# A change to a kernel

A Trainium2 kernel in Tile. Each change is traced through the code before it is run; then its result is given, and at the end why.

## The inputs

From the reference program:

~~~python
D_MODEL = 2048
BATCH = 1
SEQ = 512
DEPTH = 2
CHUNK = 64
N_META = 16
D_A = D_MODEL // 2
CONV_WIDTH = 31
H_B = 8
DH_B = D_MODEL // (2 * H_B)
D_C = D_MODEL // 8
H_IDX = 16
D_IDX = 64
TOPK_MAX = 256
Q_BLOCK = 128
N_BUCKETS = 32
MAX_DISTANCE = 128
D_MIX_EVEN = D_A + H_B * DH_B
EVEN_SPLITS = (D_A, D_A, D_A, H_B * DH_B, D_C, H_B * DH_B, H_IDX * D_IDX, D_IDX, H_IDX)
P_EVEN = sum(EVEN_SPLITS)
H_C = 16
DK_C = D_MODEL // H_C
DV_C = D_MODEL // H_C
D_REC = H_C * DK_C
N_EVEN = (DEPTH + 1) // 2
N_ODD = DEPTH // 2
RMS_EPS = 1e-6
LN_EPS = 1e-5
NEG_INF = -1e30
kernel_name = 'chunk_causal_hybrid_conv_dsa_hgrn2'
_drawn_inputs = setup_inputs
def setup_inputs(seed: int = 0) -> dict:
    key = jax.random.key(seed)
    ks = jax.random.split(key, 20)
    nrm = lambda k, shape, s: jax.random.normal(k, shape, jnp.float32) * s
    return {
        'x': nrm(ks[0], (BATCH, SEQ, D_MODEL), 1.0),
        'meta_tokens': nrm(ks[1], (N_META, D_MODEL), 1.0),
        'norm_gain': 1.0 + nrm(ks[2], (DEPTH, D_MODEL), 0.02),
        'final_norm_gain': 1.0 + nrm(ks[3], (D_MODEL,), 0.02),
        'rel_bias_table': nrm(ks[4], (N_BUCKETS, H_B), 0.5),
        'w_in_even': nrm(ks[5], (N_EVEN, D_MODEL, P_EVEN), D_MODEL ** -0.5),
        'conv_w': nrm(ks[6], (N_EVEN, CONV_WIDTH, D_A), CONV_WIDTH ** -0.5),
        'conv_b': nrm(ks[7], (N_EVEN, D_A), 0.01),
        'conv_ln_gain': 1.0 + nrm(ks[8], (N_EVEN, D_A), 0.02),
        'conv_ln_bias': nrm(ks[9], (N_EVEN, D_A), 0.01),
        'kv_norm_gain': 1.0 + nrm(ks[10], (N_EVEN, D_C), 0.02),
        'w_uk': nrm(ks[11], (N_EVEN, H_B, D_C, DH_B), D_C ** -0.5),
        'w_uv': nrm(ks[12], (N_EVEN, H_B, D_C, DH_B), D_C ** -0.5),
        'w_out_even': nrm(ks[13], (N_EVEN, D_MIX_EVEN, D_MODEL), D_MIX_EVEN ** -0.5),
        'w_in_odd': nrm(ks[14], (N_ODD, D_MODEL, 4 * D_REC), D_MODEL ** -0.5),
        'lb_logits': nrm(ks[15], (DEPTH, D_REC), 0.1),
        'rec_norm_gain': 1.0 + nrm(ks[16], (N_ODD, D_REC), 0.02),
        'w_out_odd': nrm(ks[17], (N_ODD, D_REC, D_MODEL), D_REC ** -0.5),
    }
def setup_inputs(seed=0):
    import zlib
    import numpy as np
    out = dict(_drawn_inputs(seed))
    spreads = {}
    factors = {'norm_gain': 2.893,
     'final_norm_gain': 8.64,
     'conv_b': 8.0,
     'conv_ln_gain': 31.73,
     'conv_ln_bias': 58.231,
     'kv_norm_gain': 8.0,
     'lb_logits': 8.0,
     'rec_norm_gain': 25.773}
    for name, (base, spread) in spreads.items():
        noise = np.random.default_rng([zlib.crc32(name.encode()), seed]).standard_normal(out[name].shape)
        drawn = base * np.exp(spread * noise) if base else spread * noise
        out[name] = __import__('jax').numpy.asarray(drawn.astype(out[name].dtype))
    for name, factor in factors.items():
        out[name] = (out[name] * factor).astype(out[name].dtype)
    return out
~~~

## The kernel

This version passes the check below. Parts that the changes do not touch are left out, as marked.

~~~python
import math
from contextlib import ExitStack
import numpy as np
import concourse.bass as bass
import concourse.bass_isa as bass_isa
import concourse.tile as tile
from concourse import mybir
from concourse._compat import with_exitstack
F32 = mybir.dt.float32
F32R = mybir.dt.float32r
F16 = mybir.dt.float16
U8 = mybir.dt.uint8
# ... lines 13 to 15 left out
OP = mybir.AluOpType
AX = mybir.AxisListType.X
SEQ = 512
NM = 16
T = SEQ + NM
HT = T // 2
D = 2048
KT = D // 128
HB = 8
NB = 4
TOPK = 128
CW = 31
# ... lines 28 to 33 left out
BOFF = 527
LEVELS = (1, 2, 4, 8, 16, 32, 64)
KS, QS = 2.0 ** 14, 1.0
EROLE = {"gt": "em", "gb": "em", "qh": "em", "rstd": "em", "u": "em",
         "z": "ec", "acc": "ec", "sq": "ec",
# ... lines 39 to 45 stand in the diff
V_CW = 48
V_CB = V_CW + 8 * CW
V_LG = V_CB + 8
V_LB = V_LG + 8
V_KV = V_LB + 8
# ... lines 51 to 54 left out
S_KW, S_QI, S_C, S_GLU, S_GQ, S_GA = 0, 3, 1, 11, 27, 43
# ... lines 56 to 58 left out
S_OO = S_G + 16
NS = S_OO + 16
@with_exitstack
def trunk_kernel(ctx: ExitStack, tc: tile.TileContext, x: bass.AP, w: bass.AP, wukv: bass.AP,
# ... lines 63 to 65 left out
    V, S, G, P, Q = nc.vector, nc.scalar, nc.gpsimd, nc.tensor, nc.sync
    def band(level):
        return tc.high_priority(level * 1000000)
    WGT, EVAC, SIDE, CONV = 5, 4, 3, 2
    consts = ctx.enter_context(tc.tile_pool(name="consts", bufs=1, side="left"))
    wpool = ctx.enter_context(tc.tile_pool(name="wpool", bufs=3, side="left"))
    main_ps = ctx.enter_context(tc.tile_pool(name="main_ps", bufs=3, space=bass.MemoryType.PSUM))
    side_ps = ctx.enter_context(tc.tile_pool(name="side_ps", bufs=3, space=bass.MemoryType.PSUM))
    dram = ctx.enter_context(tc.tile_pool(name="dram", bufs=1, space=bass.MemoryType.DRAM))
    def cst(shape, dt, name):
        return consts.tile(shape, dt, name=name, bufs=1)
    def ps1():
        return side_ps.tile([128, 512], F32, name="s1", bufs=4)
    def pso():
        return side_ps.tile([128, 512], F32, name="po", bufs=1)
# ... lines 81 to 84 left out
    Q.dma_start(vec, vecs)
    ident = cst([128, 128], F32, "ident")
    Q.dma_start(ident, ident_in)
# ... lines 88 to 95 left out
    ones_a = ones_of(1.0 / 1024, "ones_a")
    ones_h = cst([128, 128], F32R, "ones_h")
    S.activation(ones_h, ones_c, AF.Copy, scale=2.0)
# ... lines 99 to 102 left out
    eps_l = cst([128, 1], F32, "eps_l")
    V.memset(eps_l, LN_EPS)
# ... lines 105 to 107 left out
    for n in [512] * 10 + [264, 264, 512] * 6:
        P.matmul(warm[:, :n], warm_in[:, :128], warm_in[:, :n], start=True, stop=True)
# ... lines 110 to 117 left out
        V.tensor_scalar(u, total.bitcast(I32), 24, 23, op0=OP.logical_shift_right, op1=OP.logical_shift_left)
# ... lines 119 to 128 left out
    with band(WGT + 1):
        for i, (at, n) in enumerate(((V_G0, 16), (V_G1, 16), (V_LG, 8), (V_LB, 8), (V_KV, 2), (V_RG, 16))):
            V.tensor_reduce(vabs[:, i:i + 1], vec[:, at:at + n], axis=AX, op=OP.max, apply_absolute_value=True)
        V.memset(vabs[:, 6:], 0.0)
        all_sum(vmax, vabs, bass_isa.ReduceOp.absmax)
        V.tensor_tensor(vmax, vmax, vmax, op=OP.mult)
# ... lines 135 to 138 left out
        for i, at in enumerate((V_G0, V_G1)):
            V.tensor_scalar(gains[:, i, :], vec[:, at:at + 16], xscale[i][0], None, op0=OP.mult)
    stat = cst([128, 3, 16], F32, "stat")
    with band(WGT + 1):
        V.memset(stat, 0.0)
    with band(CONV):
        V.tensor_scalar(vec[:, V_CW:V_CB], vec[:, V_CW:V_CB], 0.5, None, op0=OP.mult)
    def load_raw(s, pieces=1):
        w32 = wpool.tile([128, 2048], F32, name="w32", bufs=3)
        n = 2048 // pieces
        for i in range(pieces):
            queued["Q"] = Q.dma_start(w32[:, i * n:(i + 1) * n], w[s, :, i * n:(i + 1) * n])
        return w32
    def square_sum(src, ss):
        junk = wpool.tile([128, 2048], BF16, name="junk", bufs=1)
        S.activation(junk[:, :src.shape[-1]], src, AF.Square, accum_out=ss)
# ... lines 155 to 160 left out
        V.tensor_scalar(inv, u, back, None, op0=OP.add)
        return sc.bitcast(F32), inv.bitcast(F32)
    def split_weights(src, sc):
        hi = wpool.tile([128, 1024], F16, name="wh", bufs=5)
        lo = wpool.tile([128, 1024], F16, name="wl", bufs=5)
        queued["S"] = S.activation(hi, src, AF.Identity, scale=sc)
        V.scalar_tensor_tensor(lo, src, sc, hi, op0=OP.mult, op1=OP.subtract)
        return hi, lo
    def behind(name):
        return tc.issue_after(queued[name].ins) if name in queued else ExitStack()
    def load(s, back, keep=None, known=None):
        w32 = load_raw(s)
        if known is None:
            ss = wpool.tile([128, 1], F32, name="ss", bufs=4)
            with behind("S"):
                square_sum(w32, ss)
            total = wpool.tile([128, 1], F32, name="tot", bufs=4) if keep is None else keep
            all_sum(total, ss)
            known = scales(total, back)
# ... lines 180 to 190 stand in the diff
        parts = [(p[:, :sl.stop - sl.start], sl) for p, sl in parts]
        with band(WGT):
            hi, lo, inv = load(s, back, keep, known)
        for n, half in enumerate(order):
            for o, sl in parts:
                for k in range(8):
                    kt = half * 8 + k
                    xh, xl = X[kt]
                    ws = slice(k * 128, k * 128 + 128)
                    if xh.shape[-1] == SEQ:
# ... lines 201 to 207 stand in the diff
        for w32, m, ring in todo:
            ring = [r or bank for r in ring]
            parts = [(r(), sl) for r, sl in zip(ring, columns(True))]
            jobs.append((w32, m, [(p[:, :sl.stop - sl.start], sl) for p, sl in parts]))
            with band(WGT):
# ... lines 213 to 216 left out
        for k in range(KT):
            for w32, m, parts in jobs:
                for o, sl in parts:
                    queued["P"] = P.matmul(o[:m], w32[:, k * 128:k * 128 + m], X[k][:, sl],
                                           start=k == 0, stop=k == KT - 1)
        return [parts for w32, m, parts in jobs]
    def put(dst, parts, inv):
        o = T - dst.shape[-1]
        for p, sl in parts:
            S.activation(dst[:, sl.start - o:sl.stop - o], p[:dst.shape[0]], AF.Identity, scale=inv)
    def evac(dst, parts, rstd):
        o = T - dst.shape[-1]
        for p, sl in parts:
            V.tensor_tensor(dst[:, sl.start - o:sl.stop - o], p[:dst.shape[0]], rstd[:dst.shape[0], sl],
                            op=OP.mult)
    def split_rounded(pool, src):
        xh = pool.tile([128, T], F32R, name="ch", bufs=2)
        xl = pool.tile([128, T], F32R, name="cl", bufs=2)
        S.activation(xh, src, AF.Identity)
        V.tensor_tensor(xl, src, xh.bitcast(F32), op=OP.subtract)
        return xh, xl
    def split(pair, src, scale):
        xh, xl = pair[:, 0, :], pair[:, 1, :]
        S.activation(xh, src, AF.Identity, scale=scale)
        V.scalar_tensor_tensor(xl, src, scale, xh, op0=OP.mult, op1=OP.subtract)
        return xh, xl
    def mean_bcast(ones, src, tmp, n=T, ring=(None, None)):
        pieces = []
        step = HT if n == T else n
        for o in range(0, n, step):
            p = (ring[len(pieces)] or ps1)()
            for j, s in enumerate(src):
                P.matmul(p[:, :step], ones, s[:, o:o + step], start=j == 0, stop=j == len(src) - 1)
            pieces.append((p[:, :step], slice(o, o + step)))
        return pieces
    def rstd_from(pieces, dst, eps, tmp=None):
        for p, sl in pieces:
            S.activation(dst[:, sl], p, AF.Ln, bias=eps)
            done = S.activation(dst[:, sl], dst[:, sl], AF.Exp, scale=-0.5)
            if tmp is not None:
                t = tmp[:, sl]
                S.activation(t, dst[:, sl], AF.Square)
                V.scalar_tensor_tensor(t, p, eps, t, op0=OP.add, op1=OP.mult)
                S.activation(t, t, AF.Identity, scale=-0.5, bias=c15)
                V.tensor_tensor(dst[:, sl], dst[:, sl], t, op=OP.mult)
        return done
    bdram = dram.tile([HB, 16, BL], F32, name="bdram")
    mbd = dram.tile([HB, 128, T], F32, name="mbd")
# ... lines 265 to 267 left out
    def sum_steps(sa, sb, d, first=0):
        k1, k2 = slice(first, first + 1024), slice(1024 - first, 2048 - first)
        a1, a2, b1, b2 = w[sa, :, k1], w[sa, :, k2], w[sb, :, k1], w[sb, :, k2]
        return [[(d[0], b1, 0), (d[2], a1, 0)], [(d[0], b2, 1), (d[2], b1, 1)], [(d[1], d[0], 0)],
                [(d[1], a1, 1)], [(d[3], d[1], 0)], [(d[3], a2, 1)]]
    def waves(first, sums, at=0):
        steps = [sum_steps(first + 2 * p, first + 2 * p + 1, d, at) for p, d in enumerate(sums)]
        return [t for h in range(len(sums) + 5) for p in range(len(sums)) if 0 <= h - p < 6 for t in steps[p][h - p]]
    def send(todo, n, name="G"):
        with band(CONV), behind(name):
            for _ in range(min(n, len(todo))):
                dst, src, add = todo.pop(0)
                G.dma_start(dst, src, accum_op=OP.add if add else OP.bypass)
    xp = ctx.enter_context(tc.tile_pool(name="xp", bufs=KT, side="left"))
    r1 = tc.tile_pool(name="r1", bufs=2, side="left")
    E = r1.__enter__()
    ev = ExitStack()
    epools = {"es": E, "ek": E}
    def et(shape, dt, name, bufs):
        return epools[EROLE.get(name, "es")].tile(shape, dt, name=name, bufs=bufs)
    for role in ("ec", "ei", "em"):
        epools[role] = ev.enter_context(tc.tile_pool(name=role, bufs=2, side="right"))
# ... lines 290 to 294 left out
    with band(WGT + 1):
        for k in range(KT):
            shape, name, bufs = STAGE[k]
# ... lines 298 to 308 left out
    with band(EVAC):
        for k in range(KT):
# ... lines 311 to 314 left out
            else:
                sq = et([128, T], F32, "sq", 3)
# ... lines 317 to 321 left out
    with band(WGT):
        for k in range(KT):
            t = et([128, T], F32, "sq", 3)
            V.tensor_tensor(t, xin[k], rstd0, op=OP.mult)
            X0.append(split(xp.tile([128, 2, T], F16, name="x", bufs=KT), t, gains[:, 0, k:k + 1]))
# ... lines 327 to 330 left out
    def wk(t):
        return NM + 128 * (t + 1)
# ... lines 333 to 337 left out
    wiT = et([128, NB, NM], F32, "wiT", 1)
    with band(SIDE):
# ... lines 340 to 348 left out
        kih = epools["ei"].tile([128, T], F32R, name="kih", bufs=1)
        kil = epools["ei"].tile([128, T], F32R, name="kil", bufs=1)
# ... lines 351 to 358 left out
    for j in range(2):
        c = et([128, T], F32, "gb", 2)
        with band(EVAC):
            evac(c, cps[j], rstd0)
        with band(SIDE):
            sq = et([128, T], F32, "sq", 3)
            S.activation(sq, c, AF.Square)
        cn.append(c)
        csq.append(sq)
    with band(SIDE):
# ... lines 369 to 371 left out
        V.tensor_copy(msk1[:, 0, 0:128:2], ident[:, 0:128:2])
# ... lines 373 to 375 left out
        for o in range(0, BL, 352):
# ... lines 377 to 379 left out
            p = ps1()
            P.matmul(p[:HB, :352], rt, oh[:32, :352], start=True, stop=True)
            S.activation(brow[:HB, :352], p[:HB, :352], AF.Copy)
            G.dma_start(bdram[:, :, o:o + 352], brow[:HB, None, :352].to_broadcast([HB, 16, 352]))
    CX = []
    with band(SIDE):
        rc = et([128, T], F32, "acc", 2)
        rstd_from(mean_bcast(ones_c, csq, None), rc, eps_r, et([128, T], F32, "sq", 3))
        for j in range(2):
            V.scalar_tensor_tensor(cn[j], cn[j], col(V_KV + j), rc, op0=OP.mult, op1=OP.mult)
            CX.append(split_rounded(E, cn[j]))
    blocks = [(0, NM)] + [(NM + 128 * b, 128) for b in range(NB)]
    def keys_values(pr):
        with band(WGT):
            w32 = wpool.tile([128, 2048], F32, name="w32", bufs=3)[:, :1024]
            Q.dma_start(w32, wukv[pr])
            hi = E.tile([128, 1024], F32R, name="uh", bufs=1)
            lo = E.tile([128, 1024], F32R, name="ul", bufs=1)
            S.activation(hi, w32, AF.Copy)
            V.tensor_tensor(lo, w32, hi.bitcast(F32), op=OP.subtract)
            ss = wpool.tile([128, 1], F32, name="ss", bufs=4)
            square_sum(w32[:, 512:], ss)
            all_sum(stat[:, 2, pr:pr + 1], ss)
        Ks = []
        for hh in range(2):
            Kh = et([128, T], F32, "Kh", 3)
            for half in range(2):
                sl = slice(half * HT, half * HT + HT)
                p = ps1()
                n = 0
                for k in range(2):
                    ws = slice((2 * hh + k) * 128, (2 * hh + k + 1) * 128)
                    for a, b in ((hi, 0), (hi, 1), (lo, 0)):
                        P.matmul(p[:, :HT], a[:, ws], CX[k][b][:, sl], start=n == 0, stop=n == 5)
                        n += 1
                S.activation(Kh[:, sl], p[:, :HT], AF.Copy, scale=128.0 ** -0.5)
            Ks.append(Kh)
        Vs = [et([128, 5, 128], F32, "Vt", 3) for _ in range(2)]
        for Vh in Vs:
            G.memset(Vh[:, 0, :], 0.0)
        for i, (s0, ns) in enumerate(blocks):
            p = ps1()
            n = 0
            for k in range(2):
                ws = slice(512 + k * 256, 512 + (k + 1) * 256)
                for a, b in ((hi, 0), (hi, 1), (lo, 0)):
                    P.matmul(p[:ns, :256], CX[k][b][:, s0:s0 + ns], a[:, ws], start=n == 0, stop=n == 5)
                    n += 1
            for hh in range(2):
                S.activation(Vs[hh][:ns, i, :], p[:ns, hh * 128:(hh + 1) * 128], AF.Copy)
        return Ks, Vs
    M = []
    for t in range(NB):
        m = et([128, wk(t)], F32, f"mask{t}", 1)
        with band(SIDE):
            G.memset(m, 0.0)
            G.memset(m[:64, wk(t) - 64:], NEG)
        M.append(m)
    def scores(j):
        ps, inv = stripe(S_QI + j, X0, back0, wide=False)
        send(later, 2)
        qab = E.tile([128, 2 * SEQ], F32R, name=("uh", "ul")[j % 2], bufs=1)
        qa, qb = qab[:, :SEQ], qab[:, SEQ:]
        ql = wide(F32R)[:, :SEQ]
        lo, up = slice(0, 64), slice(64, 128)
        with band(EVAC):
            for q, hi, lw, hf, other in ((qa, qa, ql, lo, up), (qb, ql, qb, up, lo)):
                S.activation(hi[hf], ps[0][0][hf], AF.Identity, scale=inv[hf])
# ... lines 448 to 468 stand in the diff
                m8 = et([128, 8], F32, "m8", 2)
                V.max(m8, M[t])
                V.match_replace(M[t], m8, M[t], TAKEN)
            V.tensor_scalar(M[t], M[t], -2e38, NEG, op0=OP.is_gt, op1=OP.mult)
            V.memset(M[t][:64, wk(t) - 64:], NEG)
    Z = []
    def glu(i):
        ps, inv = stripe(S_GLU + 2 * i, X0, half0)
        g = et([128, T], F32, "gt", 3)
        with band(EVAC):
            for p, sl in ps:
                S.activation(g[:, sl], p, AF.Tanh, scale=inv)
# ... lines 481 to 490 left out
        eng = V
        with band(CONV):
            eng.tensor_scalar(z, u[:, :T], col(V_CW + i * CW), col(V_CB + i), op0=OP.mult, op1=OP.add)
            for j in range(1, CW):
                eng.scalar_tensor_tensor(z, u[:, j:j + T], col(V_CW + i * CW + j), z,
                                         op0=OP.mult, op1=OP.add)
        Z.append(z)
    def gate(s, dst, keep=None, known=None):
        ps, inv = stripe(s, X0, back0, keep=keep, known=known)
        a = et([128, T], F32, "gt", 3)
        with band(EVAC):
            put(a, ps, inv)
            S.activation(dst, a, AF.Tanh, scale=0.5)
# ... lines 504 to 514 stand in the diff
            L = e
            st = et([128, 4], F32, "st", 3)
            parts = ((0, W),) if W <= 512 else ((0, HT), (HT, W))
            for i, (s0, s1) in enumerate(parts):
                p = ps1()
                P.matmul(p[:nq, :s1 - s0], qh[:, q0:q0 + nq], Kh[:, s0:s1], start=True, stop=True)
                V.tensor_tensor_reduce(L[:nq, s0:s1], p[:nq, :s1 - s0], e[:nq, s0:s1], -1.0,
                                       st[:nq, i - 1:i] if i else BIG, OP.add, OP.min,
                                       st[:nq, i:i + 1])
            i = len(parts) - 1
            S.activation(L[:nq, :W], L[:nq, :W], AF.Exp, bias=st[:nq, i:i + 1], scale=-1.0,
                         accum_out=st[:nq, 2:3])
# ... lines 527 to 560 stand in the diff
                kv.append(keys_values(h // 2))
        gb = et([128, T], F32, "gb", 2)
        gate(S_GQ + 2 * h, gb, stat[:, 1, h:h + 1])
        aside(True)
        ps, inv = stripe(S_GQ + 2 * h + 1, X0, back0)
        aside(True)
# ... lines 567 to 574 stand in the diff
    gasum = gaq[:, 3, :].bitcast(F32)
    seen = []
    left = [(S_GA + i, n) for i in range(8) for n in range(2)] + [(S_OE + i, n) for i in range(4) for n in range(2)]
    def foreseen(sl, src):
        with band(EVAC):
# ... lines 580 to 583 left out
    def foresee():
        with band(CONV), behind("S"):
            while seen:
                square_sum(*seen.pop(0))
            if left:
                s, n = left.pop(0)
                raw = wide()[:, :1024]
                S.dma_start(raw, w[s, :, 1024 * n:1024 * (n + 1)])
                seen.append((raw, gas[:, 23 - len(left):24 - len(left)]))
        if len(left) == 7:
            foreseen(slice(0, 8), gas[:, :16].rearrange("p (a b) -> p a b", b=2))
            V.tensor_scalar(gaq[:, 2, :8], gaq[:, 0, :8], back0, None, op0=OP.add)
    def aside(late):
# ... lines 597 to 623 stand in the diff
            for i in range(3):
                V.tensor_reduce(sums[:, i:i + 1], stat[:, i, :], axis=AX, op=OP.add)
            c = [sums[:, i:i + 1] for i in range(8)]
            sq = [vmax[:, i:i + 1] for i in range(6)]
            V.tensor_scalar(c[3], sq[2], 2048.0, None, op0=OP.mult)
            V.scalar_tensor_tensor(c[3], sq[3], 2.0, c[3], op0=OP.mult, op1=OP.add)
            V.tensor_tensor(c[3], c[3], c[0], op=OP.mult)
            V.scalar_tensor_tensor(c[4], c[2], 256.0, sq[4], op0=OP.mult, op1=OP.mult)
            V.tensor_tensor(c[4], c[4], c[1], op=OP.mult)
            V.tensor_tensor(c[3], c[3], c[4], op=OP.add)
            V.scalar_tensor_tensor(c[5], c[3], 16 * 2049.0, sq[0], op0=OP.mult, op1=OP.mult)
            mscale, mback = scale_from(c[5], "mx")
            V.tensor_scalar(c[6], mscale, 0.25, None, op0=OP.mult)
            V.tensor_scalar(c[7], mscale, 0.5, None, op0=OP.mult)
        return c[6], c[7], mback
    later = waves(S_OE, esum, 1024)
# ... lines 640 to 647 stand in the diff
    foreseen(slice(8, 10), gas[:, 16:].rearrange("p (a b) -> p a b", b=4))
    gasc, gainv = gaq[:, 1, :].bitcast(F32), gaq[:, 2, :].bitcast(F32)
    mxq = mix_scale()
    t1, t2 = slice(0, HT), slice(HT, T)
    XA = [None] * 8
    PA, PB, PC, PD = ([None] * 8 for _ in range(4))
    def stage(i):
        if i == 7:
            XA[i] = MB[0]
            return
        shape, dt, name, bufs = (([128, CW - 1 + T], F32, "u", 2), ([128, T], F32R, "kih", 1),
                                 ([128, T], F32R, "kil", 1))[(0, 0, 1, 2, 0, 0, 1)[i]]
        XA[i] = et(shape, dt, name, bufs)[:, :T].bitcast(F32)
        with band(SIDE), behind("B6" if i < 4 else "B7"):
            G.dma_start(XA[i], mbd[i])
    whole, parts = [], []
    def form(half=False):
        if half:
            return parts.pop(0)
        if not whole:
            return xp.tile([128, 2, T], F16, name="x", bufs=KT)
        return whole.pop(0)()
    def slot(name, shape, bufs, dt=F32):
        def get():
            t = et(shape, dt, name, bufs)
            if len(shape) > 2:
# ... lines 674 to 676 left out
    def attention_form(i):
        x = XA[i]
        with band(SIDE):
            V.tensor_tensor(x[:, t2], x[:, t1], x[:, t2], op=OP.subtract)
            if i % 2 == 0:
                pairs_of.append(wide().bitcast(F16).rearrange("p (c a b) -> p c a b", c=2, a=2))
            PA[i] = split(pairs_of[-1][:, i % 2], x, mxq[1])
    def mixed_forms(i):
        x, z = XA[i], MA[i]
        with band(SIDE):
            PB[i] = split(form(), z, mxq[0])
            V.scalar_tensor_tensor(z[:, t2], x[:, t2], 2.0, z[:, t2], op0=OP.mult, op1=OP.add)
            V.scalar_tensor_tensor(x[:, t1], x[:, t1], 2.0, z[:, t2], op0=OP.mult, op1=OP.subtract)
            V.tensor_tensor(z[:, t1], z[:, t1], z[:, t2], op=OP.subtract)
            PC[i] = split(form(), z, mxq[0])
            if not parts:
                last = xp.tile([128, 2, T], F16, name="x", bufs=KT).rearrange("p a b -> p (a b)")
                parts.extend(last[:, c * T:(c + 1) * T].rearrange("p (a b) -> p a b", a=2) for c in range(2))
            PD[i] = split(form(True), x[:, t1], mxq[0])
    pairs_of = []
    whole.extend(slot(n, [128, T], 2, F32R) for n in ("ch", "ch", "cl", "cl"))
    KV = [slot("Kh", [128, T], 3), slot("Vt", [128, 5, 128], 3)]
    whole.extend(KV * 2)
    whole.extend([slot("L", [128, T], 5)] * 4 + [slot("pt", [128, 5, 128], 2)] * 2 + KV)
    for name in ("uh", "ul"):
        u = E.tile([128, 1024], F32R, name=name, bufs=1).bitcast(F16)
        parts.extend(u[:, c * T:(c + 1) * T].rearrange("p (a b) -> p a b", a=2) for c in range(3))
    MA = []
    for i in range(8):
        ga = et([128, T], F32, "gb", 2)
        gate(S_GA + i, ga, known=(gasc[:, i:i + 1], gainv[:, i:i + 1]))
        for n in ((0, 1, 2, 3), (4,), (5,), (), (), (), (6,), (7,))[i]:
            stage(n)
        if i < 6:
            attention_form(i)
        with band(SIDE):
            z = Z[i]
            V.tensor_tensor(z, z, rz, op=OP.mult)
            S.activation(z, z, AF.Identity, scale=col(V_LG + i), bias=col(V_LB + i))
            th = et([128, T], F32, "gt", 3)
            S.activation(th, z, AF.Tanh, scale=0.5)
            V.scalar_tensor_tensor(z, th, 1.0, z, op0=OP.add, op1=OP.mult)
            V.tensor_tensor(z, z, ga, op=OP.mult)
        MA.append(z)
# ... lines 721 to 726 stand in the diff
    up = tc.tile_pool(name="up", bufs=2, side="right", reuse_waits="tile")
    U = up.__enter__()
    rstd1 = r2p.tile([128, T], F32, name="rstd1", bufs=1)
    back1 = xscale[1][1]
# ... lines 731 to 734 left out
    def early_load(s):
        for o in (0, 1024):
            raw = ht([128, 1024], F32, "gw", 2)
            S.dma_start(raw, w[s, :, o:o + 1024])
            raws.append(raw)
    H1 = []
    HIN = []
    def residual0(name="h1", bufs=12):
        hin = U.tile([128, T], F32, name=name, bufs=bufs)
        G.dma_start(hin, x[len(HIN)])
        HIN.append(hin)
    with band(EVAC), behind("B7"):
        residual0("h0", 2)
        residual0("h0", 2)
# ... lines 749 to 751 left out
        residual0("h2", 2)
        residual0("h2", 2)
    spare = []
    def half_load(src):
        if not spare:
            t = wpool.tile([128, 2048], F32, name="w32", bufs=3)
            spare.extend((t[:, 1024:], t[:, :1024]))
        t = spare.pop()
        Q.dma_start(t, src)
        return t
    def product(p, ws, xs, start=True, stop=True, resume=True):
        hi, lo = ws
        for k in range(8):
            sl = slice(k * 128, k * 128 + 128)
            xh, xl = xs[k]
            for i, (wt, xt) in enumerate(((hi, xh), (hi, xl), (lo, xh))):
                P.matmul(p, wt[:, sl], xt, start=start and k == i == 0, stop=stop and k == 7 and i == 2,
                         skip_group_check=stop and not start and resume)
    def cut(X, sl):
        return [(xh[:, sl], xl[:, sl]) for xh, xl in X]
    def add(dst, p, scale):
        V.scalar_tensor_tensor(dst, p, scale, dst, op0=OP.mult, op1=OP.add)
    def first_square(n):
        nonlocal done
        if n == 0:
            done = S.activation(acc1, HIN[n], AF.Square)
        else:
            sq = U.tile([128, T], F32, name="sq1", bufs=2)
            done = S.activation(sq, HIN[n], AF.Square)
            V.tensor_tensor(acc1, acc1, sq, op=OP.add)
        S.dma_start(h1d[n], HIN[n])
    def fourth(src):
        t = U.tile([128, 1024], F32, name="w4", bufs=4)
        Q.dma_start(t, src)
        return t
    def pair_begin(p):
        w11, w12, w22 = w[S_OE + 2 * p, :, 1024:], w[S_OE + 2 * p, :, :1024], w[S_OE + 2 * p + 1, :, :1024]
        with band(WGT):
            w11, s1 = half_load(w11), half_load(esum[p][0])
# ... lines 791 to 796 left out
            else:
                w12, w22 = fourth(w12), fourth(w22)
                ss = wpool.tile([128, 4], F32, name="ss4", bufs=2)
                with behind("S"):
                    for i, v in enumerate((w11, s1, w12, w22)):
# ... lines 802 to 808 left out
    def pair_corner(p, raw, scale, ring):
        sc, inv, ninv = scale
        with band(WGT):
            w11, s1 = split_weights(raw[0], sc), split_weights(raw[1], sc)
# ... lines 813 to 828 left out
    def pair_rest(p, raw, scale, banks, following):
# ... lines 830 to 833 left out
        with band(WGT):
            vs = [half_load(v) if p < 2 or i in (0, 2, 3) else v
                  for i, v in enumerate((d[1], raw[2], d[2], d[3], raw[3]))]
            s2, w12, s3 = [split_weights(v, sc) for v in vs[:3]]
        nxt = pair_begin(following) if following < 8 else None
        with band(WGT):
            s4, w22 = [split_weights(v, sc) for v in vs[3:]]
        for bank_, wt, xs, first, dst, scl in ((b, s2, u2, True, ha[:, t2], ninv), (a, w12, x21, False, ha[:, t1], inv),
                                               (b, s3, z3, False, hb[:, t2], inv), (c, s4, x22, False, ha[:, t2], inv),
                                               (b, w22, z4, False, hb[:, t1], inv)):
# ... lines 844 to 875 left out
    with band(WGT):
        for n in range(KT):
            t = U.tile([128, 1024], F32, name="w4", bufs=4)[:, :T]
            V.tensor_tensor(t, H1[n], rstd1, op=OP.mult)
            X1.append(split(xp.tile([128, 2, T], F16, name="x", bufs=KT), t, gains[:, 1, n:n + 1]))
# ... lines 881 to 883 left out
    def ht(shape, dt, name, bufs=1):
        return hp.tile(shape, dt, name=name, bufs=bufs)
# ... lines 886 to 888 left out
        V.tensor_tensor(lmx, l0, l1, op=OP.max)
        loglb = ht([128, 16], F32, "loglb")
        log1m = ht([128, 16], F32, "log1m")
        V.tensor_tensor(loglb, l1, lmx, op=OP.subtract)
        V.tensor_tensor(log1m, l0, lmx, op=OP.subtract)
# ... lines 894 to 897 left out
        V.tensor_tensor(le0, le0, le1, op=OP.add)
        S.activation(le0, le0, AF.Ln)
        V.tensor_tensor(loglb, loglb, le0, op=OP.subtract)
        V.tensor_tensor(log1m, log1m, le0, op=OP.subtract)
# ... lines 902 to 917 left out
        S.activation(hi, src, AF.Copy, scale=scale)
        V.scalar_tensor_tensor(lo, src, scale, hi, op0=OP.mult, op1=OP.subtract)
    def pairs(out, kh, kl, qh, ql):
        P.matmul(out, kh, qh, start=True, stop=False)
        P.matmul(out, kh, ql, start=False, stop=False)
        return P.matmul(out, kl, qh, start=False, stop=True)
    def rec_head(h, fz, q, v):
# ... lines 925 to 927 left out
        S.activation(a, a, AF.Exp, scale=-1.0)
        S.activation(a, a, AF.Ln, bias=1.0)
        b = ht([128, T], F32, "tb", 2)
        V.scalar_tensor_tensor(b, fz, 0.0, a, op0=OP.max, op1=OP.add)
        k = ht([128, T], F32, "k", 2)
        S.activation(k, b, AF.Exp, scale=-1.0, bias=log1m[:, hc])
        V.scalar_tensor_tensor(a, fz, 0.0, a, op0=OP.min, op1=OP.subtract)
# ... lines 935 to 939 left out
        S.activation(sg, sg, AF.Exp, scale=-1.0)
        S.activation(sg, sg, AF.Ln, bias=1.0)
        S.activation(sg, sg, AF.Exp, scale=-1.0)
        V.tensor_tensor(q, q, sg, op=OP.mult)
# ... lines 944 to 954 left out
        def parts(slot, m, kall, q0):
            kh, kl, qh, ql = cur
# ... lines 957 to 959 left out
        def products():
            kh, kl, qh, ql = cur
            p = ps1()
            def slot(i):
                for j in range(NB):
                    ks, qs = slice(128 * j, 128 * (j + 1)), slice(64 * j, 64 * (j + 1))
                    last = pairs(p[:, 256 * i + 64 * j:256 * i + 64 * (j + 1)], kh[:, i, ks], kl[:, i, ks],
# ... lines 967 to 972 left out
        for li, m in enumerate(LEVELS):
# ... lines 974 to 983 left out
            else:
                parts(1 - li % 2, m, False, qup)
                if li % 2 == 0:
                    p = products()
                    for i in range(2):
                        mm = m // 2 if i == 0 else m
# ... lines 990 to 1029 left out
        sq = ht([128, SEQ], F32, "sg", 2)
# ... lines 1031 to 1033 left out
        sl = ht([128, SEQ], F32R, "sl", 1)
        V.tensor_tensor(sl, sq, sh.bitcast(F32), op=OP.subtract)
        rs = ht([128, SEQ], F32, "rs", 1)
        p = ps1()
        P.matmul(p, ones_h, sh, start=True, stop=False)
        P.matmul(p, ones_h, sl, start=False, stop=True)
        rstd_from([(p, slice(0, SEQ))], rs, eps_r)
        V.tensor_tensor(on, o, rs, op=OP.mult)
# ... lines 1042 to 1051 left out
        for dst, i in ((fz, 0), (q, 1), (v, 2)):
# ... lines 1053 to 1084 left out
        V.tensor_reduce(gsum, gss, axis=AX, op=OP.add)
# ... lines 1086 to 1091 left out
        V.tensor_scalar(ginv, gu, back1, None, op0=OP.add)
# ... lines 1093 to 1114 left out
        sl = slice(4 * c, 4 * c + 4)
# ... lines 1116 to 1151 left out
    def add_square(n, sl, gain=True):
        h2 = H2[n]
        if n == 0:
            S.activation(acc2[:, sl], h2[:, sl], AF.Square)
            sq = None
        else:
            sq = ht([128, SEQ], F32, "q", 2)
            last = S.activation(sq[:, sl], h2[:, sl], AF.Square)
# ... lines 1160 to 1174 left out
    def pair_stripes(n):
        p = n // 2
        w11, s1, s2, w12, s3, s4, w22 = pair_weights(p)
# ... lines 1178 to 1199 left out
        product(b, s3, z3, start=False)
        with band(EVAC):
            add(hb[:, t2], b, inv)
        product(c, s4, x22, start=False)
# ... lines 1204 to 1212 left out
    with band(WGT):
        for n in (KT - 2, KT - 1):
            residual(n)
        W = {n: load(S_OO + n, oback, known=(osc[:, 7:8], oinv[:, 7:8])) for n in (KT - 2, KT - 1)}
    for c in range(2):
        tk = slice(c * HS, (c + 1) * HS)
        for n in (KT - 2, KT - 1):
            p = bank()[:, :HS]
            hi, lo, inv = W[n]
# ... lines 1222 to 1226 left out
        with band(EVAC):
            sq, last = got
# ... lines 1229 to 1238 left out
        with band(EVAC if c else SIDE):
            at = 0
# ... lines 1241 to 1244 left out
                    o = wpool.tile([128, 2048], F32, name="w32", bufs=3)
                else:
                    o = wpool.tile([128, 1024], F16, name=("wh", "wl")[g - 3], bufs=5).bitcast(F32)
# ... lines 1248 to 1259 left out
def _layout(inputs):
# ... lines 1261 to 1266 left out
    at = 0
# ... lines 1268 to 1312 left out
def kernel(**inputs):
# ... lines 1314 to 1319 left out
    for name in _ORDER:
        arrays[f"in_{name}_dram"] = lay[name]
        args.append(nc.dram_tensor(f"in_{name}_dram", lay[name].shape,
                                   mybir.dt.from_np(lay[name].dtype), kind="ExternalInput").ap())
    args.append(nc.dram_tensor("out_0_dram", (KT, 128, SEQ), F32, kind="ExternalOutput").ap())
# ... lines 1325 to 1329 left out
~~~

## The check

Each version is built for the chip and then run in the instruction-level simulator with its race detector on. The run must end, and the outputs must be finite and agree with the reference within bounds. A version can fail by a data race, a semaphore race, a deadlock, NaN or inf, wrong values, a read of memory that it has not written, or a refusal by the build. The simulator fills memory that was never written with NaN and refuses most reads of bytes that still belong to an earlier tile. Tile gives a tile its slot at its first write; tiles of one tag take their slots in the order in which the code first writes them, while other ready work may be reordered; a deadlock over slots is found when the kernel is built.

## Change 1, to the kernel above

~~~diff
--- before.py
+++ after.py
@@ -39,7 +39,7 @@
          "Kh": "ek", "Vt": "ek",
          "kih": "ei", "kil": "ei", "wiT": "ei", "ki": "ei", "rt": "ei", "m8": "ei",
          "mask0": "ei", "mask1": "ei", "mask2": "ei", "mask3": "ei"}
-EVEN = "g0 s0 g1 s1 g2 s2 g3 s3 s4 s5 s6 s7 k0 k1 k2 k3 h0 h1 h2 g4 g5 h3 g6 h4 h5 g7 n0 h6 h7".split()
+EVEN = "g0 s0 g1 s1 g2 s2 g3 s3 s4 s5 s6 s7 k0 k1 k2 k3 h0 h1 h2 g4 g5 h3 g6 h4 g7 h5 n0 h6 h7".split()
 STAGE = ([([128, T], "z", 8)] * 8 + [([128, T], "Kh", 3)] * 3 + [([128, 5, 128], "Vt", 3)] * 3
          + [([128, T], "L", 5)] * 2)
 V_G0, V_G1, V_GF = 0, 16, 32
@@ -180,11 +180,23 @@
         sc, inv = known
         halves = [split_weights(w32[:, 1024 * n:1024 * (n + 1)], sc) for n in range(2)]
         return [h[0] for h in halves], [h[1] for h in halves], inv
+    flow, clock, tasks = [], [0.0], []
+    def at(us, job):
+        tasks.append((us, len(tasks), job))
+    def catch_up(last=False):
+        tasks.sort(key=lambda v: v[:2])
+        while tasks and (last or tasks[0][0] < clock[0]):
+            us, _, job = tasks.pop(0)
+            after = next((i for t, i in flow if t >= us), None)
+            with tc.issue_after(after.ins) if after is not None else ExitStack():
+                job()
+            tasks.sort(key=lambda v: v[:2])
     def bank():
         return main_ps.tile([128, 512], F32, name="mps", bufs=3)
     def columns(wide):
         return (slice(0, HT), slice(HT, T)) if wide else (slice(NM, T),)
     def stripe(s, X, back, wide=True, order=(0, 1), ring=None, keep=None, known=None):
+        catch_up()
         cols = columns(wide)
         ring = [r or bank for r in ring or (None, None)]
         parts = [(r(), sl) for r, sl in zip(ring, cols)]
@@ -201,7 +213,9 @@
                         sl = slice(0, SEQ)
                     P.matmul(o, hi[half][:, ws], xh[:, sl], start=n == 0 and k == 0, stop=False)
                     P.matmul(o, hi[half][:, ws], xl[:, sl], start=False, stop=False)
-                    P.matmul(o, lo[half][:, ws], xh[:, sl], start=False, stop=n == 1 and k == 7)
+                    mm = P.matmul(o, lo[half][:, ws], xh[:, sl], start=False, stop=n == 1 and k == 7)
+                    clock[0] += 3 * o.shape[-1] / 2350
+                    flow.append((clock[0], mm))
         return parts, inv
     def raw_stripes(X, gain, todo):
         jobs = []
@@ -448,21 +462,23 @@
                 V.scalar_tensor_tensor(lw[hf], ps[0][0][hf], inv[hf], hi[hf].bitcast(F32),
                                        op0=OP.mult, op1=OP.subtract)
                 G.dma_start(q[other], ql[hf])
-        with band(SIDE):
-            for t in range(NB):
-                for hh in range(2):
-                    h, W = 2 * j + hh, wk(t)
-                    q = (qa, qb)[hh]
-                    qs = slice(128 * t, 128 * (t + 1))
-                    for s0, s1 in (((0, W),) if W <= 512 else ((0, HT), (HT, W))):
-                        p = ps1()
-                        se = max(s1, s0 + 256)
-                        P.matmul(p[:, :se - s0], q[:, qs], kih[:, s0:se], start=True, stop=False)
-                        P.matmul(p[:, :se - s0], q[:, qs], kil[:, s0:se], start=False, stop=True)
-                        r = et([128, T], F32, "sq", 3)
-                        S.activation(r[:, :s1 - s0], p[:, :s1 - s0], AF.Relu)
-                        V.scalar_tensor_tensor(M[t][:, s0:s1], r[:, :s1 - s0], wiT[:, t, h:h + 1],
-                                               M[t][:, s0:s1], op0=OP.mult, op1=OP.add)
+        def dots(t, hh):
+            h, W = 2 * j + hh, wk(t)
+            q = (qa, qb)[hh]
+            qs = slice(128 * t, 128 * (t + 1))
+            with band(SIDE):
+                for s0, s1 in (((0, W),) if W <= 512 else ((0, HT), (HT, W))):
+                    p = ps1()
+                    se = max(s1, s0 + 256)
+                    P.matmul(p[:, :se - s0], q[:, qs], kih[:, s0:se], start=True, stop=False)
+                    P.matmul(p[:, :se - s0], q[:, qs], kil[:, s0:se], start=False, stop=True)
+                    r = et([128, T], F32, "sq", 3)
+                    S.activation(r[:, :s1 - s0], p[:, :s1 - s0], AF.Relu)
+                    V.scalar_tensor_tensor(M[t][:, s0:s1], r[:, :s1 - s0], wiT[:, t, h:h + 1],
+                                           M[t][:, s0:s1], op0=OP.mult, op1=OP.add)
+        for t in range(NB):
+            for hh in range(2):
+                at(clock[0] + 7.0 + 1.2 * (2 * t + hh), lambda t=t, hh=hh: dots(t, hh))
     def select(t):
         with band(SIDE):
             for _ in range(TOPK // 8):
@@ -504,11 +520,12 @@
             V.scalar_tensor_tensor(dst, dst, 1.0, a, op0=OP.add, op1=OP.mult)
     MB = []
     def attend(h, qh, gb, Kh, Vt):
-        o = pso()
+        state = {}
+        base = clock[0]
         def softmax(t, nq, q0, W):
             e = et([128, T], F32, "L", 5)
             queued[f"B{h}"] = G.dma_start(e[:nq, :W], bias_rows(h, q0, nq, 0, W))
-            if t is not None:
+            if t < NB:
                 queued["B"] = G.dma_start(e[:, :W], M[t], accum_op=OP.add)
                 if h >= 6:
                     send(later, 1, "B")
@@ -527,34 +544,54 @@
             V.reciprocal(st[:nq, 3:4], st[:nq, 2:3])
             S.activation(L[:nq, :W], L[:nq, :W], AF.Identity, scale=st[:nq, 3:4])
             return L
-        for t in range(NB):
-            q0, W = NM + 128 * t, wk(t)
-            L = softmax(t, 128, q0, W)
-            pt = et([128, 5, 128], F32, "pt", 2)
-            p = ps1()
-            for j in range(t + 1):
-                P.transpose(p[:, j * 128:(j + 1) * 128], L[:, NM + 128 * j:NM + 128 * (j + 1)], ident)
-            S.activation(pt[:, 1:t + 2, :], p[:, :128 * (t + 1)], AF.Copy)
-            p = ps1()
-            P.transpose(p[:, :128], L[:, :128], ident)
-            S.activation(pt[:, 0, :], p[:, :128], AF.Copy)
-            for j in range(t + 2):
-                P.matmul(o[:, 128 * t:128 * (t + 1)], Vt[:, j, :], pt[:, j, :],
-                         start=j == 0, stop=j == t + 1)
-        mb = et([128, T], F32, "L", 5)
-        V.tensor_tensor(mb[:, NM:], o, gb[:, NM:], op=OP.mult)
-        L = softmax(None, NM, 0, NM)
-        p = ps1()
-        P.transpose(p[:NM, :NM], L[:NM, :NM], ident[:NM, :NM])
-        pt = et([128, 5, 128], F32, "pt", 2)
-        V.tensor_copy(pt[:NM, 0, :NM], p[:NM, :NM])
-        p = ps1()
-        P.matmul(p[:, :NM], Vt[:NM, 0, :], pt[:NM, 0, :NM], start=True, stop=True)
-        V.tensor_tensor(mb[:, :NM], p[:, :NM], gb[:, :NM], op=OP.mult)
-        if h < 7:
-            Q.dma_start(mbd[h], mb)
-        else:
-            MB.append(mb)
+        def rows(t):
+            with band(SIDE):
+                if t == NB:
+                    state[t] = softmax(t, NM, 0, NM)
+                else:
+                    state[t] = softmax(t, 128, NM + 128 * t, wk(t))
+        def turn(t):
+            L = state[t]
+            with band(SIDE):
+                pt = et([128, 5, 128], F32, "pt", 2)
+                p = ps1()
+                if t == NB:
+                    P.transpose(p[:NM, :NM], L[:NM, :NM], ident[:NM, :NM])
+                    V.tensor_copy(pt[:NM, 0, :NM], p[:NM, :NM])
+                else:
+                    for j in range(t + 1):
+                        P.transpose(p[:, j * 128:(j + 1) * 128], L[:, NM + 128 * j:NM + 128 * (j + 1)], ident)
+                    S.activation(pt[:, 1:t + 2, :], p[:, :128 * (t + 1)], AF.Copy)
+                    p = ps1()
+                    P.transpose(p[:, :128], L[:, :128], ident)
+                    S.activation(pt[:, 0, :], p[:, :128], AF.Copy)
+            state[t] = pt
+        def values(t):
+            pt = state[t]
+            with band(SIDE):
+                if t < NB:
+                    if t == 0:
+                        state["o"] = pso()
+                    for j in range(t + 2):
+                        P.matmul(state["o"][:, 128 * t:128 * (t + 1)], Vt[:, j, :], pt[:, j, :],
+                                 start=j == 0, stop=j == t + 1)
+                    if t == NB - 1:
+                        mb = state["mb"] = et([128, T], F32, "L", 5)
+                        V.tensor_tensor(mb[:, NM:], state["o"], gb[:, NM:], op=OP.mult)
+                    return
+                mb = state["mb"]
+                p = ps1()
+                P.matmul(p[:, :NM], Vt[:NM, 0, :], pt[:NM, 0, :NM], start=True, stop=True)
+                V.tensor_tensor(mb[:, :NM], p[:, :NM], gb[:, :NM], op=OP.mult)
+                if h < 7:
+                    Q.dma_start(mbd[h], mb)
+                else:
+                    MB.append(mb)
+        for t in range(NB + 1):
+            start = base + 3.0 + 4.2 * t
+            at(start, lambda t=t: rows(t))
+            at(start + 5.5, lambda t=t: turn(t))
+            at(start + 8.5, lambda t=t: values(t))
     def head(h):
         if h % 2 == 0:
             with band(SIDE):
@@ -567,8 +604,7 @@
         qh = et([128, T], F32, "qh", 2)
         with band(EVAC):
             put(qh, ps, inv)
-        with band(SIDE):
-            attend(h, qh, gb, kv[-1][0][h % 2], kv[-1][1][h % 2])
+        attend(h, qh, gb, kv[-1][0][h % 2], kv[-1][1][h % 2])
     kv = []
     gas = cst([128, 24], F32, "gas")
     gaq = cst([128, 4, 10], I32, "gaq")
@@ -597,27 +633,35 @@
         send(later, 1 if late else 2)
         if late:
             foresee()
+    rz = None
     def layer_norm():
-        with band(CONV):
-            zs = et([128, T], F32, "acc", 2)
-            V.tensor_tensor(zs, Z[0], Z[1], op=OP.add)
-            for i in range(2, 8):
-                V.tensor_tensor(zs, zs, Z[i], op=OP.add)
-            mu = et([128, T], F32, "acc", 2)
-            for p, sl in mean_bcast(ones_a, [zs], None):
-                S.activation(mu[:, sl], p, AF.Copy)
-            vs_ = et([128, T], F32, "acc", 2)
-            for i in range(8):
-                V.tensor_tensor(Z[i], Z[i], mu, op=OP.subtract)
-                if i == 0:
-                    S.activation(vs_, Z[i], AF.Square)
-                else:
-                    sq = et([128, T], F32, "sq", 3)
-                    S.activation(sq, Z[i], AF.Square)
-                    V.tensor_tensor(vs_, vs_, sq, op=OP.add)
-            rz = et([128, T], F32, "acc", 2)
-            rstd_from(mean_bcast(ones_a, [vs_], None), rz, eps_l)
-        return rz
+        def mean():
+            with band(CONV):
+                zs = et([128, T], F32, "acc", 2)
+                V.tensor_tensor(zs, Z[0], Z[1], op=OP.add)
+                for i in range(2, 8):
+                    V.tensor_tensor(zs, zs, Z[i], op=OP.add)
+                mu = et([128, T], F32, "acc", 2)
+                for p, sl in mean_bcast(ones_a, [zs], None):
+                    S.activation(mu[:, sl], p, AF.Copy)
+                vs_ = et([128, T], F32, "acc", 2)
+                for i in range(8):
+                    V.tensor_tensor(Z[i], Z[i], mu, op=OP.subtract)
+                    if i == 0:
+                        S.activation(vs_, Z[i], AF.Square)
+                    else:
+                        sq = et([128, T], F32, "sq", 3)
+                        S.activation(sq, Z[i], AF.Square)
+                        V.tensor_tensor(vs_, vs_, sq, op=OP.add)
+            return vs_
+        def spread(vs_):
+            nonlocal rz
+            with band(CONV):
+                rz = et([128, T], F32, "acc", 2)
+                rstd_from(mean_bcast(ones_a, [vs_], None), rz, eps_l)
+        kept = []
+        at(clock[0] + 18.0, lambda: kept.append(mean()))
+        at(clock[0] + 38.0, lambda: spread(kept[0]))
     def mix_scale():
         with band(SIDE):
             sums = cst([128, 8], F32, "mxb")
@@ -640,8 +684,10 @@
     for step in EVEN:
         what, i = step[0], int(step[1:])
         if what == "n":
-            rz = layer_norm()
+            layer_norm()
         else:
+            if what == "k":
+                catch_up(True)
             {"g": glu, "s": scores, "k": select, "h": head}[what](i)
     while left or seen:
         foresee()
@@ -721,6 +767,7 @@
         if i >= 6:
             attention_form(i)
         mixed_forms(i)
+    catch_up(True)
     ev.close()
     r2 = tc.tile_pool(name="r2", bufs=1, side="right", reuse_waits="tile")
     r2p = r2.__enter__()
~~~

### Trace

1. The diff, hunk by hunk.
 - `EVEN`: g7 now stands before h5.
 - New `flow`, `clock`, `tasks`, `at`, `catch_up`. `stripe` calls `catch_up()` on entry, and each third matmul adds to `clock` and `flow`.
 - `scores`: the dot products (ps1, `sq`, `M[t]`, `kih`/`kil`, `qab` in `uh`/`ul`) become eight tasks.
 - `attend`: softmax (`L`, `st`, ps1), transposes (`pt`, ps1) and values (`po`, `L`, ps1) become fifteen tasks per head.
 - `head`: the band around `attend` is removed.
 - `layer_norm`: two tasks on `acc`, and `rz` becomes nonlocal.
 - Main loop: `catch_up(True)` before each select, and once more before `ev.close()`.

2. Names. `at` is also a loop variable above its `def` and an integer near the end of the kernel, after the last task is registered. No printed line between the `def` and the calls rebinds it in that scope; `waves` has its own parameter. `rz = None` stands in the enclosing function before `nonlocal rz`. The lambdas bind `t=t, hh=hh`. The names hold.

3. The clock. A wide stripe has two parts of 264 columns and 16 values of kt: 32 × 3 × 264 / 2350 = 10.78. A narrow one gives 16 × 3 × 512 / 2350 = 10.46. A head has two wide stripes, 21.57 in all.

4. Does the deferral in `scores` overwrite or block a live `qab`? Take s4, s5, s6, with c the clock after s4. Its dots are due at c+7.0 up to c+15.4. The s5 stripe opens at c and emits none of them. The s6 stripe opens at c+10.46 and emits those at 7.0, 8.2 and 9.4. s6 then writes `uh` (bufs=1), which waits for the five remaining dots of s4, traced at s7's stripe. Those need ps1, `sq`, and `kih`, and an edge to matmuls of the s6 stripe. No ps1 tile of s6 comes before them in code, and the s6 matmuls need only weights and a bank. No cycle appears there from the printed lines; the body of `wide` is not shown.

5. k0 runs `catch_up(True)`, so all dots precede the selects. `keys_values(0)` then takes two `Kh` and two `Vt` tiles, K0, K1, V0, V1. The staging tiles of those tags were read long before.

6. Head 0. Let B be the clock after its second stripe. The tasks are: rows at B+3, 7.2, 11.4, 15.6, 19.8; turns at B+8.5, 12.7, 16.9, 21.1, 25.3; values at B+11.5, 15.7, 19.9, 24.1, 28.3.
 - Head 1, gate stripe: `catch_up` sees clock = B and emits none of these.
 - Head 1, second stripe: clock = B+10.78. It emits rows(0), rows(1), turn(0), because of `tasks[0][0] < clock[0]`.
 - Head 1's `attend` registers its own tasks from base B+21.57. Nothing drains.

7. Head 2 follows at once ("h0 h1 h2"). Its first action is `kv.append(keys_values(h // 2))`, before any stripe. Neither `keys_values` nor `aside` calls `catch_up`. So at this point rows(2), rows(3), rows(4) and every values task of head 0, and all fifteen tasks of head 1, are still to be traced. K0, K1, V0, V1 all have readers to come.

8. Slots in `keys_values(1)`. `Kh = et([128, T], F32, "Kh", 3)`: K2 takes the third slot, and K3 needs K0 or K1 released. K0's last reader is head 0's rows(4), and K1's is head 1's rows(4). For V, `Vt` also has 3: V2 takes the last slot, and V3's `G.memset(Vh[:, 0, :], 0.0)` needs V0 or V1 released, after values(4).

9. Could those readers still run first, since the schedule is made later and other ready work may be reordered? That depends on what they share with `keys_values(1)`. It takes ps1 tiles (`s1`, bufs=4): two for K2, two for K3, five for V, nine in code order.
 - K2's two are evacuated into its free slot.
 - K3's two hold products whose `S.activation(Kh[:, sl], p[:, :HT], AF.Copy...)` cannot write until a `Kh` slot is free.
 - The first two V tiles each feed `Vs[0]` and `Vs[1]`. The copy into `Vs[1]` waits for V3's slot.
 - Four ps1 tiles are now held and none can be released. The third V tile waits.

10. Head 0's rows(2) opens its own `p = ps1()` when traced, at head 2's gate stripe, after all nine. Tiles of one tag are first written in code order, so its matmul cannot take an `s1` slot before the rest of the V tiles have taken theirs. Even with four free slots at the start, the blocked K3 and V tiles consume them. Band priorities cannot help: both sides are SIDE, and the tag order is fixed.

11. The cycle: rows(2) of head 0 waits for an `s1` slot. That slot waits for the K3 (or `Vs[1]`) evacuation, which waits for a `Kh` (or `Vt`) slot. This waits for the last read of K0 or K1, and rows(2) is itself one of the reads of K0. Head 1's reads of K1 come still later in the `s1` order. In the old version `attend` traced all reads of heads 0 and 1 before `keys_values(1)`, so the ring always moved.

12. Remaining places. `gb` (bufs=2): head 2's `gb` needs head 0's values(4), tied to a matmul at B+28.3 in head 2's own gate stripe, before the evacuation; no cycle by itself. `po` has one buffer and is opened in values(0); head 0's values(3) at B+24.1 precedes head 1's values(0) at B+33.07, so openings do not interleave. The layer norm is registered at n0 and due at +18 and +38. h6 and h7 advance the clock by 43.13, but the last `catch_up` inside h7 sees only +32.35, so `spread` drains at the first `gate(S_GA ...)` stripe, clock +43.13. `rz` is set before the first multiply by it.

13. Weighing. The `s1`/`Kh`/`Vt` cycle follows from fixed code order and buffer counts, on every schedule, and is met when slots are assigned during the build. No race or wrong value can show before that. The forecast is a deadlock over slots, at `keys_values(1)` against the deferred rows of head 0.

Verdict before the run: it deadlocks (chance of passing: 5 in 100).

### Result

The version deadlocked.

~~~text
DeadlockException: Deadlock detected!
Tile Vt_3744 (needed by I-3746, InstMemset from kernel.py::433) is waiting for a slot of tag 'Vt' (without tag= or offset=, a tile's tag is its name) of pool 'r1' (bufs=3); all of that tag's slots are held by Vt_3113, Vt_3114, Vt_3743.
Tile Kh_3726 (needed by I-3734, InstActivation from kernel.py::429) is waiting for a slot of tag 'Kh' (without tag= or offset=, a tile's tag is its name) of pool 'r1' (bufs=3); all of that tag's slots are held by Kh_3079, Kh_3096, Kh_3709.
Tile s1_3765 (needed by I-3766, InstMatmult from kernel.py::440) is waiting for a slot of tag 's1' (without tag= or offset=, a tile's tag is its name) of pool 'side_ps' (bufs=4); all of that tag's slots are held by s1_3727, s1_3735, s1_3747, s1_3756.
Tile gb_3792 (needed by I-3983, InstActivation from kernel.py::519) is waiting for a slot of tag 'gb' (without tag= or offset=, a tile's tag is its name) of pool 'em' (bufs=2); all of that tag's slots are held by gb_3162, gb_3416.
Tile qh_4156 (needed by I-4157, InstActivation from kernel.py::240) is waiting for a slot of tag 'qh' (without tag= or offset=, a tile's tag is its name) of pool 'em' (bufs=2); all of that tag's slots are held by qh_3413, qh_3696.
Tile uh_5506 (needed by I-5508, InstActivation from kernel.py::412) is waiting for a slot of tag 'uh' (without tag= or offset=, a tile's tag is its name) of pool 'r1' (bufs=1); all of that tag's slots are held by uh_3701.
Tile w32_5812 (needed by I-5813, InstDMACopy from kernel.py::150) is waiting for a slot of tag 'w32' (without tag= or offset=, a tile's tag is its name) of pool 'wpool' (bufs=3); all of that tag's slots are held by w32_5344, w32_5504, w32_5669.
Tile wh_5361 (needed by I-5363, InstActivation from kernel.py::166) is waiting for a slot of tag 'wh' (without tag= or offset=, a tile's tag is its name) of pool 'wpool' (bufs=5); all of that tag's slots are held by wh_5076, wh_5080, wh_5203, wh_5207, wh_5357.
[cut]
~~~

## Trying a fix

Step 11 found this cycle: `Vt_3744` and `Kh_3726` lack slots, and `s1_3765`, the third V product, waits behind four held `s1` tiles. Head 0's reads must be traced before `keys_values(1)`. Calling it after both stripes of `head` supplies this and keeps the deferral.

~~~diff
--- before.py
+++ after.py
@@ -594,7 +594,4 @@
             at(start + 8.5, lambda t=t: values(t))
     def head(h):
-        if h % 2 == 0:
-            with band(SIDE):
-                kv.append(keys_values(h // 2))
         gb = et([128, T], F32, "gb", 2)
         gate(S_GQ + 2 * h, gb, stat[:, 1, h:h + 1])
@@ -605,4 +602,7 @@
         with band(EVAC):
             put(qh, ps, inv)
+        if h % 2 == 0:
+            with band(SIDE):
+                kv.append(keys_values(h // 2))
         attend(h, qh, gb, kv[-1][0][h % 2], kv[-1][1][h % 2])
     kv = []
~~~

Head 2's second stripe opens at B+32.35, past head 0's last task at B+28.3. K0 and V0 then release for K3 and V3, while head 1 keeps K1 and V1: three slots of each tag suffice. Heads 4 and 6 have more stripes between. `gb` of head 2 waits for values traced one stripe later, without a shared `s1` order. The main risk is a hidden tag behind `wide`, or a second cycle near the last gates. Chance of passing: 77 in 100.

The patched version passed the check.

The run confirms that tracing `keys_values` after both stripes of `head` lets the build order every slot; the patched version was not run on a chip. The patch cures the fault for the check and keeps every deferred task. It gives up the early place of the pair's products, which were traced before that head's stripes. The worry about `wide` rested on left-out lines; neither it nor the worry about the last gates came true.

## Why change 1 failed

By the check's stated rule, tiles of one tag are first written in code order, so an allocator traced before the readers of its predecessors can take every shared PSUM slot ahead of them, and hold those slots while its copies out of PSUM wait for the `Kh` and `Vt` slots that the readers would release. Before the change, `attend` traced all reads of both heads inline, ahead of the next `keys_values`, and that protected these lines.

On a chip. The build stops while the instructions are being ordered, so no program exists and nothing reaches a chip.

The trace in hindsight. The forecast was right, and steps 7 to 11 decided it. One figure is off: step 12 says "clock +43.13"; four wide stripes give 4 × 25344 / 2350 = 43.14, and its conclusion stands.

Step 7's list leaves out head 0's turns 1 to 4, also still queued. Step 4 rested on the unprinted body of `wide`. The pass of the patched version shows that the listed waits on `gb`, `qh` and `uh` were no separate cycle, and that the layer-norm tasks of step 12 build and run in that version.

To carry over. When the readers of a tile become queued tasks while the code that allocates the next tiles of the same tag stays inline, list which reads are still untraced at that call. Then check whether both sides also share another tag, here the PSUM tag `s1`, whose slots the blocked allocator can use up.
